# HGRN2 head norm: sums of squares moved from a VectorE reduction to ScalarE accumulator outputs, with the synchronisation of the output step rearranged

A Trainium2 kernel in raw Bass, reviewed for correctness before it was run.

## The reference

~~~python
import jax, jax.numpy as jnp
from jax import lax
import numpy as np
D_MODEL = 1024
BATCH = 1
SEQ = 2048
DEPTH = 1
CHUNK = 64
QBLOCK = 128
EPS = 1e-6
D_MIX_A = D_MODEL
HGRN_EXPAND = 128
HGRN_HEADS = D_MIX_A // HGRN_EXPAND
HGRN_DK = HGRN_EXPAND
HGRN_DV = D_MIX_A // HGRN_HEADS
D_MIX_B = D_MODEL
SB_HEAD_DIM = 64
SB_HEADS = D_MIX_B // SB_HEAD_DIM
D_MIX = D_MIX_A + D_MIX_B
IN_WIDTHS = (HGRN_HEADS * HGRN_DK, HGRN_HEADS * HGRN_DK, D_MIX_A, D_MIX_A,
             D_MIX_B, D_MIX_B, D_MIX_B, D_MIX_B)
D_IN = sum(IN_WIDTHS)
IN_OFFSETS = tuple(int(v) for v in np.cumsum(IN_WIDTHS)[:-1])
kernel_name = "hybrid_hgrn2_stickbreaking_adaln_trunk"
def rms_norm(x, g):
    xf = x.astype(jnp.float32)
    y = xf * lax.rsqrt(jnp.mean(xf * xf, axis=-1, keepdims=True) + EPS)
    return (y * g.astype(jnp.float32)).astype(x.dtype)
def hgrn2_mixer(q, f_logit, i, lb):
    bsz, seq = q.shape[0], q.shape[1]
    n_chunks = seq // CHUNK
    q = jax.nn.silu(q.astype(jnp.float32))
    fl = f_logit.astype(jnp.float32)
    lb = lb.astype(jnp.float32)
    log_f = jnp.logaddexp(jnp.log(lb), jnp.log1p(-lb) + jax.nn.log_sigmoid(fl))
    k = (1.0 - lb) * jax.nn.sigmoid(-fl)
    def to_chunks(t, d):
        return t.reshape(bsz, n_chunks, CHUNK, HGRN_HEADS, d).transpose(1, 0, 3, 2, 4)
    qc = to_chunks(q, HGRN_DK)
    kc = to_chunks(k, HGRN_DK)
    ic = to_chunks(i.astype(jnp.float32), HGRN_DV)
    bc = jnp.cumsum(to_chunks(log_f, HGRN_DK), axis=3)
    causal = jnp.tril(jnp.ones((CHUNK, CHUNK), dtype=bool))[:, :, None]
    def step(state, xs):
        q_, k_, i_, b_ = xs
        diff = b_[:, :, :, None, :] - b_[:, :, None, :, :]
        decay = jnp.where(causal, jnp.exp(jnp.where(causal, diff, 0.0)), 0.0)
        scores = jnp.einsum('bhtd,bhsd,bhtsd->bhts', q_, k_, decay)
        b_last = b_[:, :, -1, :]
        o = (jnp.einsum('bhts,bhsv->bhtv', scores, i_)
             + jnp.einsum('bhtd,bhdv->bhtv', q_ * jnp.exp(b_), state))
        k_dec = k_ * jnp.exp(b_last[:, :, None, :] - b_)
        state = jnp.exp(b_last)[..., None] * state + jnp.einsum('bhsd,bhsv->bhdv', k_dec, i_)
        return state, o
    s0 = jnp.zeros((bsz, HGRN_HEADS, HGRN_DK, HGRN_DV), jnp.float32)
    _, o = lax.scan(step, s0, (qc, kc, ic, bc))
    return o.transpose(1, 0, 3, 2, 4).reshape(bsz, seq, HGRN_HEADS, HGRN_DV)
def stick_breaking_attention(q, k, v):
    seq = q.shape[1]
    scale = SB_HEAD_DIM ** -0.5
    qh = q.astype(jnp.float32).transpose(0, 2, 1, 3)
    kh = k.astype(jnp.float32).transpose(0, 2, 1, 3)
    vh = v.astype(jnp.float32).transpose(0, 2, 1, 3)
    outs = []
    for nb in range(seq // QBLOCK):
        t0, t1 = nb * QBLOCK, (nb + 1) * QBLOCK
        z = jnp.einsum('bhtd,bhsd->bhts', qh[:, :, t0:t1], kh[:, :, :t1]) * scale
        mask = jnp.arange(t1)[None, :] < (t0 + jnp.arange(QBLOCK))[:, None]
        log_keep = jnp.where(mask, jax.nn.log_sigmoid(-z), 0.0)
        rc = lax.cumsum(log_keep, axis=3, reverse=True)
        after = jnp.concatenate([rc[..., 1:], jnp.zeros_like(rc[..., :1])], axis=-1)
        w = jnp.where(mask, jnp.exp(jax.nn.log_sigmoid(z) + after), 0.0)
        outs.append(jnp.einsum('bhts,bhsd->bhtd', w, vh[:, :, :t1]))
    o = jnp.concatenate(outs, axis=2)
    return o.transpose(0, 2, 1, 3)
def setup_inputs(seed: int = 0) -> dict:
    key = jax.random.key(seed)
    ks = jax.random.split(key, 12)
    f32 = jnp.float32
    x = jax.random.normal(ks[0], (BATCH, SEQ, D_MODEL), f32)
    c = jax.random.normal(ks[1], (BATCH, D_MODEL), f32)
    w_ada = jax.random.normal(ks[2], (DEPTH, D_MODEL, 3 * D_MODEL), f32) * (0.5 * D_MODEL ** -0.5)
    b_ada = jax.random.normal(ks[3], (DEPTH, 3 * D_MODEL), f32) * 0.01
    norm_g = 1.0 + 0.01 * jax.random.normal(ks[4], (DEPTH, D_MODEL), f32)
    w_in = jax.random.normal(ks[5], (DEPTH, D_MODEL, D_IN), f32) * D_MODEL ** -0.5
    lb_logits = jax.random.normal(ks[6], (DEPTH, HGRN_HEADS * HGRN_DK), f32)
    hgrn_norm_g = 1.0 + 0.01 * jax.random.normal(ks[7], (DEPTH, HGRN_DV), f32)
    sb_norm_g = 1.0 + 0.01 * jax.random.normal(ks[8], (DEPTH, SB_HEAD_DIM), f32)
    w_out = jax.random.normal(ks[9], (DEPTH, D_MIX, D_MODEL), f32) * D_MIX ** -0.5
    final_g = 1.0 + 0.01 * jax.random.normal(ks[10], (D_MODEL,), f32)
    return {"x": x, "c": c, "w_ada": w_ada, "b_ada": b_ada, "norm_g": norm_g,
            "w_in": w_in, "lb_logits": lb_logits, "hgrn_norm_g": hgrn_norm_g,
            "sb_norm_g": sb_norm_g, "w_out": w_out, "final_g": final_g}
def reference(x, c, w_ada, b_ada, norm_g, w_in, lb_logits, hgrn_norm_g, sb_norm_g, w_out, final_g):
    bsz, seq = x.shape[0], x.shape[1]
    lb_cum = jnp.cumsum(jax.nn.softmax(lb_logits.astype(jnp.float32), axis=0), axis=0)
    lower_bounds = lb_cum - lb_cum[0:1]
    c_act = jax.nn.silu(c)
    for layer in range(DEPTH):
        mod = c_act @ w_ada[layer] + b_ada[layer]
        shift, scale, gate = jnp.split(mod, 3, axis=-1)
        h = rms_norm(x, norm_g[layer]) * (1.0 + scale[:, None, :]) + shift[:, None, :]
        u = h @ w_in[layer]
        a_q, a_f, a_i, a_g, b_q, b_k, b_v, b_g = jnp.split(u, IN_OFFSETS, axis=-1)
        o_a = hgrn2_mixer(a_q, a_f, a_i, lower_bounds[layer])
        o_a = rms_norm(o_a, hgrn_norm_g[layer]).reshape(bsz, seq, D_MIX_A)
        o_a = (o_a * jax.nn.silu(a_g.astype(jnp.float32))).astype(x.dtype)
        o_b = stick_breaking_attention(b_q.reshape(bsz, seq, SB_HEADS, SB_HEAD_DIM),
                                       b_k.reshape(bsz, seq, SB_HEADS, SB_HEAD_DIM),
                                       b_v.reshape(bsz, seq, SB_HEADS, SB_HEAD_DIM))
        o_b = rms_norm(o_b, sb_norm_g[layer]).reshape(bsz, seq, D_MIX_B)
        o_b = (o_b * jax.nn.silu(b_g.astype(jnp.float32))).astype(x.dtype)
        y = jnp.concatenate([o_a, o_b], axis=-1) @ w_out[layer]
        x = x + gate[:, None, :] * y
    return rms_norm(x, final_g)
_drawn_inputs = setup_inputs
def setup_inputs(seed=0):
    import zlib
    import numpy as np
    out = dict(_drawn_inputs(seed))
    spreads = {}
    factors = {'b_ada': 7.178, 'norm_g': 8.0, 'hgrn_norm_g': 8.0, 'sb_norm_g': 8.0, 'final_g': 5.845}
    for name, (base, spread) in spreads.items():
        noise = np.random.default_rng([zlib.crc32(name.encode()), seed]).standard_normal(out[name].shape)
        drawn = base * np.exp(spread * noise) if base else spread * noise
        out[name] = __import__('jax').numpy.asarray(drawn.astype(out[name].dtype))
    for name, factor in factors.items():
        out[name] = (out[name] * factor).astype(out[name].dtype)
    return out
~~~

## The kernel before

This version passed the check below.

Parts that the change does not touch are left out, as marked.

~~~python
from contextlib import ExitStack
import concourse.bass as bass
from concourse import mybir
F32 = mybir.dt.float32
F32R = mybir.dt.float32r
I32 = mybir.dt.int32
BF16 = mybir.dt.bfloat16
ALU = mybir.AluOpType
ACT = mybir.ActivationFunctionType
AX = mybir.AxisListType
P = 128
D = 1024
SEQ = 2048
KD = D // P
TB = SEQ // P
TG = SEQ // 512
EPS = 1e-6
GH = 8
GD = 128
SH = 16
SD = 64
NHEAD = GH + SH
WC = 256
NCH = 8 * D // WC
CH_T = D // WC
KO = 2 * D // P
KH = KD // 2
NP7 = 7
HALF = SEQ // 2
NLEV = 8
NPRED = 6
class Mem:
    def __init__(self, nc, stack):
        self.nc, self.stack = nc, stack
    def sb(self, name, shape, dt=F32):
        return self.stack.enter_context(self.nc.sbuf_tensor(name, shape, dt))
    def ps(self, name, shape):
        return self.stack.enter_context(self.nc.psum_tensor(name, shape, F32))
    def sem(self, name):
        return self.stack.enter_context(self.nc.semaphore(name))
def condition(nc, io, keep, pt, sv_rows, h_scr):
    with ExitStack() as stack:
        m = Mem(nc, stack)
        AC = 256
# ... lines 45 to 92 left out
        with nc.Block() as block:
# ... lines 94 to 151 left out
            def _(act):
# ... lines 153 to 161 left out
                def squares(g):
# ... lines 163 to 165 left out
                    for b in range(4):
                        if g or b:
                            act.wait_ge(sq_ready, 4 * g + b)
                        nc.scalar.activation(junk[:, :], xg(g)[:, b, :], ACT.Square,
                                             accum_out=stat[:, 0, b:b + 1]).then_inc(sq_ready, 1)
                    act.wait_ge(var_ready, g + 1)
                    nc.scalar.activation(stat[:, 2, :], stat[:, 1, :], ACT.Sqrt).then_inc(root_ready, 1)
# ... lines 173 to 188 left out
            def _(dve):
# ... lines 190 to 204 left out
                def norm(g):
                    dve.wait_ge(sq_ready, 4 * (g + 1))
                    v, root, y, a = (stat[:, j, :] for j in (1, 2, 3, 4))
                    nc.vector.tensor_scalar(v, stat[:, 0, :], 1.0 / D, EPS, ALU.mult, ALU.add).then_inc(var_ready, 1)
                    dve.wait_ge(root_ready, g + 1)
                    step(nc.vector.reciprocal(y, root))
# ... lines 211 to 217 left out
                def take_mod(n):
# ... lines 219 to 225 left out
                    else:
                        dst = keep["gate"][:, (n - n_mod) * AC:(n - n_mod + 1) * AC]
                        nc.vector.tensor_tensor(dst, mod_ps[n % 2][:, 0:AC], dst, ALU.add).then_inc(mod_taken, 1)
                for n in range(3):
                    take_mod(n)
# ... lines 231 to 265 left out
H_READY = {1: 4, 5: 8, 2: 12, 4: 16}
# ... lines 267 to 282 left out
def sum_h(nc, dve, pt, p, i):
    x, done = pt["h_raw"], pt["h_sum"]
    if i == 0:
        wait_raw(dve, pt, p, 2)
        second = 3 if p else 4
        wait_raw(dve, pt, p, second)
        nc.vector.tensor_tensor(x[:, 3], x[:, 2], x[:, second], ALU.add).then_inc(done, 1)
    elif i == 1:
        dve.wait_ge(done, 4 * p + 1)
# ... lines 292 to 322 left out
W_PIECES = [(0, 1), (1, 5), (5, 7)]
W_ROUND = {0: 1, 2: 2, 1: 3}
# ... lines 325 to 345 left out
PROJ = [("gq", True, 0), ("gf", True, 1), ("sq", True, 4), ("sk", True, 5),
        ("gi", False, 2), ("gg", False, 3), ("sv", False, 6), ("sg", False, 7)]
def project(nc, io, keep, pt, scr, h_scr):
    with ExitStack() as stack:
# ... lines 350 to 358 left out
        b4 = [m.ps(f"b4_ps{i}", [P, 512]) for i in range(2)]
        t_ps = [m.ps(f"pt_ps{i}", [P, 512]) for i in range(2)]
        one_ready = m.sem("one_ready")
        sum_ready = m.sem("sum_ready")
# ... lines 363 to 369 left out
        NT = 2 * NCH
        PIECE_OF = [0, 1, 1, 1, 1, 2, 2]
        SUMS = {0: 3, 1: 4, 3: 5}
        QUAD = {0: (1, 1), 1: (1, 0), 2: (0, 0), 3: (0, 1)}
# ... lines 374 to 419 left out
        with nc.Block() as block:
# ... lines 421 to 482 left out
            def _(act):
                def shape(n, q):
# ... lines 485 to 497 left out
                    g = sg[:, q % 2, :]
                    if name in ("sq", "sk"):
                        nc.scalar.activation(g.bitcast(F32R), u, ACT.Copy).then_inc(fa_ready, 1)
                    elif name == "gf":
# ... lines 502 to 536 left out
            def _(dve):
                def shape(n, q):
# ... lines 539 to 545 left out
                    if name == "gq":
                        ins = nc.vector.tensor_tensor(dst, u, g, ALU.mult)
                    elif name in ("sq", "sk"):
                        ins = nc.vector.tensor_tensor(dst, u, g, ALU.subtract)
                    elif name == "gf":
                        hd = n % CH_T * 2 + QUAD[q][1]
                        lb0, lb1 = keep["lb"][:, 0, hd:hd + 1], keep["lb"][:, 1, hd:hd + 1]
                        nc.vector.tensor_scalar(g, g, lb1, None, ALU.mult)
                        ins = nc.vector.tensor_scalar(dst, dst, lb1, lb0, ALU.mult, ALU.add)
                    else:
                        col = keep["g_hgrn" if name == "gg" else "g_stick"][:, 0:1]
                        ins = nc.vector.scalar_tensor_tensor(dst, u, col, g, ALU.mult, ALU.mult)
                    ins.then_inc(fd_ready, 1)
                def summed(n, k):
                    e = n % 2
                    s1, s2, s3 = (s_buf[q][:, e, :] for q in (1, 3, 0))
                    dst, bank, add, product, needs = ((s2, b2, s1, 2, 0), (s3, b3, s2, 3, 1), (s3, b4[e], s3, 4, 2),
                                                      (s1, b3, s2, 5, 1), (s2, b4[e], s2, 7, 1))[k]
                    dve.wait_ge(u_ready, 7 * n + product)
# ... lines 565 to 569 left out
                    if k == 1:
                        wait_free(dve, n, 0)
                    nc.vector.tensor_tensor(dst, bank[:, :], add, ALU.add).then_inc(sum_ready, 1)
                for n in range(NT):
                    p, opening = n // NCH, n % NCH == 0
# ... lines 575 to 664 left out
def hgrn(nc, io, keep, ahead, scr, o_scr):
    with ExitStack() as stack:
        m = Mem(nc, stack)
        HB = P // 2
# ... lines 669 to 675 left out
        state = m.sb("hst", [P, 2, TB, GD])
        tot = m.sb("htot", [P, 2, SEQ])
        og = m.sb("hog", [P, 2, TB, GD])
        sqr = m.sb("hsqr", [P, 2, 512])
        near = m.sb("hnear", [P, 2, TB, HB])
        mask = m.sb("hmask", [P, NPRED, HB], I32)
        ps = [[m.ps(f"hps{e}{b}", [P, 512]) for b in range(4)] for e in range(2)]
        mask_in = m.sem("mask_in")
        q_in = [m.sem(f"q_in{s}") for s in range(4)]
        k_in = [m.sem(f"k_in{e}") for e in range(2)]
        f_in = [m.sem(f"f_in{e}") for e in range(2)]
        val_in = [m.sem(f"val_in{e}") for e in range(2)]
        gat_in = [m.sem(f"gat_in{e}") for e in range(2)]
        zeroed = m.sem("h_zeroed")
        placed = [m.sem(f"h_placed{e}") for e in range(2)]
        mm_ready = [m.sem(f"mm_ready{e}") for e in range(2)]
        bank_free = [[m.sem(f"bank_free{e}{b}") for b in range(4)] for e in range(2)]
        q_level = m.sem("q_level")
        k_level = m.sem("k_level")
        tot_ready = m.sem("tot_ready")
        sq_ready = m.sem("hsq_ready")
        red_ready = m.sem("hred_ready")
        st_step = m.sem("st_step")
        passed = m.sem("h_passed")
        og_ready = m.sem("og_ready")
        og_stored = [m.sem(f"og_stored{e}") for e in range(2)]
        n_two = GH // 4
        STEPS = 11
        KL = 2 * (NLEV - 1)
        T_, DS_, O_ = 8, 9, 10
        BANKS = [2 if s < NLEV - 1 else 4 for s in range(STEPS)]
        HOME = [2 * (s % 2) if s < NLEV - 1 else 0 for s in range(STEPS)]
        MM0 = [sum(BANKS[:s]) for s in range(STEPS + 1)]
        MB = MM0[STEPS]
        TURN = [[sum(HOME[x] <= b < HOME[x] + BANKS[x] for x in range(s)) for b in range(4)] for s in range(STEPS + 1)]
        def count(i, u, each, c):
            return i * (2 * each) + (u * each + c)
        def tot_at(e, j):
            if j == 0:
                return f[:, e, :]
            lo = SEQ - (SEQ >> (j - 1))
            return tot[:, e, lo:lo + (SEQ >> j)]
        def decay_at(u, e):
# ... lines 719 to 726 left out
        with nc.Block() as block:
            @block.sync
            def _(sp):
                sp.sem_inc(og_stored[0], 16)
                sp.sem_inc(og_stored[1], 16)
                def load_qkf(i, u, first):
                    for e in range(2):
                        rows = bass.ds(i * (4 * P) + (2 * u + e) * P, P)
                        if u >= 2:
                            sp.wait_ge(mm_ready[e], count(i, u - 2, MB, MB))
                        if first:
                            sp.dma_start(k[:, e, :], scr["gf"][1][rows, :]).then_inc(k_in[e], 16)
# ... lines 739 to 743 left out
                    for e in range(2):
                        if not first:
                            rows = bass.ds(i * (4 * P) + (2 * u + e) * P, P)
                            sp.wait_ge(mm_ready[e], count(i, u - 1, MB, MM0[T_ + 1]))
                            sp.dma_start(k[:, e, :], scr["gf"][1][rows, :]).then_inc(k_in[e], 16)
                def load_vg(i, u, e, first):
                    cols = bass.ds(i * (4 * GD) + (2 * u + e) * GD, GD)
                    if not first:
                        sp.wait_ge(mm_ready[e], count(i, u - 1, MB, MB))
                    sp.dma_start(val[:, e], scr["gi"][0][:, :, cols].rearrange("b p n -> p b n")).then_inc(val_in[e], 16)
                    if not first:
                        sp.wait_ge(og_ready, count(i, u - 1, 8, 4 * (e + 1)))
                    sp.dma_start(gat[:, e], scr["gg"][0][:, :, cols].rearrange("b p n -> p b n")).then_inc(gat_in[e], 16)
                def store(i, u, e):
                    sp.wait_ge(og_ready, count(i, u, 8, 4 * (e + 1)))
                    cols = bass.ds(i * (4 * GD) + (2 * u + e) * GD, GD)
                    sp.dma_start(o_scr[:, :, cols].rearrange("b p n -> p b n"), og[:, e]).then_inc(og_stored[e], 16)
                def turn(i, u):
# ... lines 762 to 780 left out
                for e in range(2):
                    sp.wait_ge(mm_ready[0], count(n_two - 1, 0, MB, MB))
                    sp.wait_ge(mm_ready[1], count(n_two - 1, 0, MB, MB))
                    for part in range(2):
                        for dup in range(2):
                            sp.dma_start(ahead["q"][dup * SD:(dup + 1) * SD, 0, e, part, :].bitcast(F32),
                                         scr["sq"][part][e * SD:(e + 1) * SD, 0:D]).then_inc(ahead["q_in"][0], 16)
                for e in range(2):
                    store(n_two - 1, 1, e)
                    sp.wait_ge(og_stored[e], 16 * (2 * n_two + 1))
            @block.tensor
            def _(pe):
                ident = keep["ident"]
                with nc.tensor.Fori(0, n_two) as i:
                    for u in range(2):
                        for s in range(STEPS):
                            for e in range(2):
                                if s == 0:
                                    pe.wait_ge(k_in[e], count(i, u, 16, 16))
                                    pe.wait_ge(q_in[2 * u + e], i * 16 + 16)
                                elif s <= NLEV:
                                    pe.wait_ge(q_level, count(i, u, 2 * NLEV, 2 * (s - 1) + e + 1))
                                    if s >= 2:
                                        pe.wait_ge(k_level, count(i, u, KL, 2 * (s - 2) + e + 1))
                                elif s == DS_:
                                    pe.wait_ge(val_in[e], count(i, u, 16, 16))
                                elif s == O_:
                                    pe.wait_ge(placed[e], count(i, u, 2, 4))
                                for b in range(HOME[s], HOME[s] + BANKS[s]):
                                    pe.wait_ge(bank_free[e][b], count(i, u, TURN[STEPS][b], TURN[s][b] + 1))
                                    if s < NLEV - 1:
                                        for r in range(8):
                                            c = 8 * (b - HOME[s]) + r
                                            for h in range(2):
                                                half = slice(c * P + h * HB, c * P + (h + 1) * HB)
                                                mm = nc.tensor.matmul(ps[e][b][h * HB:(h + 1) * HB, r * HB:(r + 1) * HB], k[:, e, half],
                                                                      q[:, 2 * u + e, half], start=True, stop=True)
                                        mm.then_inc(mm_ready[e], 1)
                                        continue
                                    for r in range(4):
                                        c = 4 * b + r
                                        out = ps[e][b][:, r * P:(r + 1) * P]
                                        toks = slice(c * P, (c + 1) * P)
                                        if s == NLEV - 1:
                                            half = slice(c * P, c * P + HB)
                                            last = slice(c * P + HB, (c + 1) * P)
                                            mm = nc.tensor.matmul(out[0:HB, HB:P], k[:, e, half], q[:, 2 * u + e, last],
                                                                  start=True, stop=True)
                                        elif s == T_:
                                            mm = nc.tensor.transpose(out, k[:, e, toks], ident[:, :])
                                        elif s == DS_:
                                            if c < TB - 1:
                                                mm = nc.tensor.matmul(out, kt[:, e, c, :], val[:, e, c, :], start=True, stop=True)
                                        else:
                                            mm = nc.tensor.matmul(out, sc[:, e, toks], val[:, e, c, :], start=True, stop=(c == 0))
                                            if c > 0:
                                                mm = nc.tensor.matmul(out, q[:, 2 * u + e, toks], state[:, e, c, :], start=False, stop=True)
                                    mm.then_inc(mm_ready[e], 1)
            @block.scalar
            def _(act):
                with nc.scalar.Fori(0, n_two) as i:
                    for u in range(2):
                        for s in (6, 7, T_, O_):
                            for e in range(2):
                                for b in range(HOME[s], HOME[s] + BANKS[s]):
                                    act.wait_ge(mm_ready[e], count(i, u, MB, MM0[s] + b - HOME[s] + 1))
                                    if s == 6:
                                        src = ps[e][b][:, :].rearrange("p (c n) -> p c n", c=8)
                                        dst = near[:, e, 8 * (b - HOME[s]):8 * (b - HOME[s]) + 8, :]
                                        nc.scalar.activation(dst[0:32, :, 32:64], src[0:32, :, 32:64], ACT.Copy)
                                        nc.scalar.activation(dst[64:96, :, 32:64], src[64:96, :, 32:64],
                                                             ACT.Copy).then_inc(bank_free[e][b], 1)
                                        continue
                                    src = ps[e][b][:, :].rearrange("p (c n) -> p c n", c=4)
                                    dst = sc[:, e, b * 512:(b + 1) * 512].rearrange("p (c n) -> p c n", c=4)
                                    if s == 7:
                                        nc.scalar.activation(dst[0:64, :, 64:128], src[0:64, :, 64:128],
                                                             ACT.Copy).then_inc(bank_free[e][b], 1)
                                    elif s == T_:
                                        nc.scalar.activation(kt[:, e, 4 * b:4 * b + 4, :], src, ACT.Copy).then_inc(bank_free[e][b], 1)
                                    else:
                                        act.wait_ge(red_ready, count(i, u, 8, 4 * e + b + 1))
                                        nc.scalar.activation(sqr[:, b % 2, :], ps[e][b][:, :], ACT.Square).then_inc(sq_ready, 1)
                                if s == 7:
                                    act.wait_ge(bank_free[e][3], count(i, u, TURN[STEPS][3], TURN[s + 1][3] + 1))
                                    act.wait_ge(bank_free[e][1], count(i, u, TURN[STEPS][1], TURN[s + 1][1] + 1))
                                    whole = sc[:, e, :].rearrange("p (c n) -> p c n", c=TB)
                                    nc.scalar.activation(whole[0:HB, :, 0:HB], near[0:HB, e, :, :], ACT.Copy).then_inc(placed[e], 1)
                                    nc.scalar.activation(whole[HB:P, :, HB:P], near[HB:P, e, :, :], ACT.Copy).then_inc(placed[e], 1)
            @block.gpsimd
            def _(pool):
                TL = 2 * (NLEV - 1)
                def total(i, u, e, j):
                    if j == 1:
                        pool.wait_ge(f_in[e], count(i, u, 16, 16))
                    else:
                        pool.wait_ge(tot_ready, count(i, u, TL, 2 * (j - 2) + e + 1))
                    two = tot_at(e, j - 1).rearrange("p (b s) -> p b s", s=2)
                    out = tot_at(e, j) if j < NLEV - 1 else decay_at(u, e)
                    nc.gpsimd.tensor_tensor(out, two[:, :, 0], two[:, :, 1], ALU.mult).then_inc(tot_ready, 1)
                def levels(i, u, first):
                    for s in range(1, NLEV):
                        for e in range(2):
                            j = s - 1
                            if first:
                                total(i, u, e, s)
                            if j > 0:
                                pool.wait_ge(k_level, count(i, u, KL, 2 * (s - 2) + e + 1))
                                pool.wait_ge(tot_ready, count(i, u, TL, 2 * (j - 1) + e + 1))
                            pool.wait_ge(mm_ready[e], count(i, u, MB, MM0[s + 1]))
                            kk = level_views(k, e, j, 0)
                            nc.gpsimd.tensor_tensor(kk, kk, pair_tot(e, j, 1), ALU.mult).then_inc(k_level, 1)
# ... lines 893 to 898 left out
                        for e in range(2):
                            total(i, u, e, j)
                levels(0, 0, True)
                totals(0, 1)
                levels(0, 1, False)
                with nc.gpsimd.Fori(0, n_two - 1) as i:
                    totals(i, 2)
                    levels(i, 2, False)
                    totals(i, 3)
                    levels(i, 3, False)
            @block.vector
            def _(dve):
                nc.vector.memset(sc[:, 0, :], 0.0).then_inc(zeroed, 1)
                nc.vector.memset(sc[:, 1, :], 0.0).then_inc(zeroed, 1)
                nc.vector.memset(state[:, :, 0, :], 0.0).then_inc(zeroed, 1)
                nc.vector.memset(near[:, :, :, :], 0.0).then_inc(zeroed, 1)
                for e in range(2):
                    nc.vector.sem_inc(placed[e], 2)
                for e in range(2):
                    for b in range(4):
                        nc.vector.sem_inc(bank_free[e][b], 1)
                nc.vector.sem_inc(red_ready, 2)
                dve.wait_ge(mask_in, 16)
                dve.wait_ge(zeroed, 4)
                with nc.vector.Fori(0, n_two) as i:
                    for u in range(2):
                        for s in range(NLEV):
                            for e in range(2):
                                if s < NPRED:
                                    for b in range(HOME[s], HOME[s] + BANKS[s]):
                                        dve.wait_ge(mm_ready[e], count(i, u, MB, MM0[s] + b - HOME[s] + 1))
                                        if s == 0 and b == HOME[s]:
                                            dve.wait_ge(placed[e], count(i, u, 2, 2))
                                        nc.vector.sem_inc(passed, 1)
                                        dst = near[:, e, 8 * (b - HOME[s]):8 * (b - HOME[s]) + 8, :]
                                        nc.vector.copy_predicated(dst, mask[:, s, :].unsqueeze(1).to_broadcast([P, 8, HB]),
                                                                  ps[e][b][:, :].rearrange("p (c n) -> p c n", c=8)).then_inc(bank_free[e][b], 1)
                                else:
                                    dve.wait_ge(mm_ready[e], count(i, u, MB, MM0[s + 1]))
                                if s == 0:
                                    dve.wait_ge(f_in[e], count(i, u, 16, 16))
                                    nc.vector.tensor_tensor(q[:, 2 * u + e, :], q[:, 2 * u + e, :], f[:, e, :], ALU.mult).then_inc(q_level, 1)
                                else:
# ... lines 942 to 944 left out
                                        dve.wait_ge(tot_ready, count(i, u, 2 * (NLEV - 1), 2 * (j - 1) + e + 1))
                                    qq = level_views(q, 2 * u + e, j, 1)
                                    nc.vector.tensor_tensor(qq, qq, pair_tot(e, j, 0), ALU.mult).then_inc(q_level, 1)
                        for e in range(2):
                            decay = decay_at(u, e)
                            dve.wait_ge(tot_ready, count(i, u, 2 * (NLEV - 1), 2 * (NLEV - 2) + e + 1))
                            for c in range(TB - 1):
                                b, r = c // 4, c % 4
                                if r == 0:
                                    dve.wait_ge(mm_ready[e], count(i, u, MB, MM0[DS_] + b + 1))
                                if c > 0:
                                    dve.wait_ge(st_step, count(i, u, 2 * (TB - 1), e * (TB - 1) + c))
                                nc.vector.scalar_tensor_tensor(state[:, e, c + 1, :], state[:, e, c, :], decay[:, c:c + 1],
                                                               ps[e][b][:, r * P:(r + 1) * P], ALU.mult, ALU.add).then_inc(st_step, 1)
                                if r == 3 or c == TB - 2:
                                    dve.wait_ge(st_step, count(i, u, 2 * (TB - 1), e * (TB - 1) + c + 1))
                                    nc.vector.sem_inc(bank_free[e][b], 1)
                        for e in range(2):
                            dve.wait_ge(gat_in[e], count(i, u, 16, 16))
                            dve.wait_ge(og_stored[e], count(i, u, 16, 16))
                            for b in range(4):
                                dve.wait_ge(sq_ready, count(i, u, 8, 4 * e + b + 1))
                                nc.vector.tensor_reduce(keep["stats"][:, bass.ds(i * (4 * TB) + ((2 * u + e) * TB + 4 * b), 4)],
                                                        sqr[:, b % 2, :].rearrange("p (c n) -> p c n", c=4), AX.X,
                                                        ALU.add).then_inc(red_ready, 1)
                                nc.vector.tensor_tensor(og[:, e, 4 * b:4 * b + 4, :], ps[e][b][:, :].rearrange("p (c n) -> p c n", c=4),
                                                        gat[:, e, 4 * b:4 * b + 4, :], ALU.mult).then_inc(og_ready, 1)
                                dve.wait_ge(og_ready, count(i, u, 8, 4 * e + b + 1))
                                nc.vector.sem_inc(bank_free[e][b], 1)
def stick(nc, io, keep, ahead, scr, o_scr):
    pieces = []
    for qb in range(TB):
        end = (qb + 1) * P
        cut = 0 if end <= D else (512 if end <= D + 512 else D)
        pieces.append((qb, cut, end - cut))
        if cut:
            pieces.append((qb, 0, cut))
    NP = len(pieces)
    PP = 2 * NP
    parts = [[(lo + a, min(512, width - a)) for a in range(0, width, 512)] for _, lo, width in pieces]
    before = [sum(len(x) for x in parts[:n]) for n in range(NP)]
    NS = sum(len(x) for x in parts)
    group_end = [max(n for n in range(NP) if pieces[n][0] // 4 == g) for g in range(4)]
    half_end = max(n for n in range(NP) if pieces[n][0] < TB // 2)
    SCALE = float(SD) ** -0.5
    NH2 = SH // 2
    with ExitStack() as stack:
# ... lines 992 to 1002 left out
        og = m.sb("aog", [P, TB, 2 * SD])
        sqr = m.sb("asqr", [P, 512])
        unit_b = m.sb("unit_b", [P, P], BF16)
        never_b = m.sb("never_b", [P, P], BF16)
        never = keep["never"]
        z_ps = [m.ps(f"z_ps{e}", [P, D]) for e in range(2)]
        t_ps = [m.ps(f"t_ps{a}", [P, 512]) for a in range(2)]
        o_ps = m.ps("o_ps", [P, 512])
        r_ps = m.ps("r_ps", [P, 512])
        q_in, k_in, never_in = ahead["q_in"], ahead["k_in"], ahead["never_in"]
        val_in = m.sem("aval_in")
# ... lines 1014 to 1023 left out
        r_ready = m.sem("ar_ready")
        sq_ready = m.sem("asq_ready")
        red_ready = m.sem("ared_ready")
        og_ready = m.sem("aog_ready")
        og_stored = m.sem("aog_stored")
        n_it = NH2 // 2
        LAG_T, LAG_AV, LAG_OT, LAG_R, LAG_SQ, LAG_OG = 2, 3, 4, 5, 6, 7
# ... lines 1031 to 1051 left out
        with nc.Block() as block:
            @block.sync
            def _(sp):
                def rows_of(i, b, e):
                    return bass.ds(i * (4 * SD) + (2 * b + e) * SD, SD)
                def cols_of(i, b):
                    return bass.ds(i * (4 * SD) + b * (2 * SD), 2 * SD)
                def load_q(i, b, h):
                    toks = slice(h * D, (h + 1) * D)
                    for e in range(2):
                        for part in range(2):
                            for dup in range(2):
                                dst = q[dup * SD:(dup + 1) * SD, h, e, part, :].bitcast(F32)
                                sp.dma_start(dst, scr["sq"][part][rows_of(i, b, e), toks]).then_inc(q_in[h], 16)
                def load_k(i, b):
                    for e in range(2):
# ... lines 1068 to 1078 left out
                def store(i, b):
                    sp.wait_ge(og_ready, i * 8 + (4 * (b + 1) + 1))
                    cols = bass.ds(i * (4 * SD) + (D + b * 2 * SD), 2 * SD)
                    sp.dma_start(o_scr[:, :, cols].rearrange("b p n -> p b n"), og[:, :, :]).then_inc(og_stored, 16)
                def turn(i, b, more, more2):
# ... lines 1084 to 1094 left out
                    if more2:
                        load_g(i + 1, b)
                sp.sem_inc(og_stored, 16)
                load_v(0, 0)
                load_q(0, 0, 1)
# ... lines 1100 to 1121 left out
            def _(pe):
                nc.tensor.sem_inc(r_ready, 1)
                pe.wait_ge(ones_set, 2)
                def scores(i, n, e):
# ... lines 1126 to 1196 left out
            def _(act):
                nc.scalar.sem_inc(keep_ready, 2)
                nc.scalar.sem_inc(ot_ready, 1)
                def step(i, n, last):
                    n2 = n - LAG_OT
# ... lines 1202 to 1206 left out
                    if there(n3, last) and group(n3) is not None:
                        act.wait_ge(r_ready, i * 8 + (group(n3) + 2))
                        act.wait_ge(red_ready, i * 8 + (group(n3) + 1))
                        nc.scalar.activation(sqr[:, :], r_ps[:, :], ACT.Square).then_inc(sq_ready, 1)
                    n1 = n - LAG_T
                    def evict(e):
# ... lines 1213 to 1230 left out
            def _(dve):
                nc.vector.sem_inc(red_ready, 1)
                nc.vector.sem_inc(og_ready, 1)
                dve.wait_ge(never_in, 16)
                nc.vector.tensor_copy(never_b[:, :], never[:, :]).then_inc(ones_set, 1)
                nc.vector.tensor_copy(unit_b[:, :], keep["ident"][:, :]).then_inc(ones_set, 1)
                dve.wait_ge(ones_set, 2)
                def step(i, n, last):
# ... lines 1239 to 1255 left out
                    if there(n2, last) and group(n2) is not None:
                        g, b, nxt = group(n2), n2 // NP % 2, n2 // PP
                        lo = 4 * (g % 4)
                        dve.wait_ge(sq_ready, i * 8 + (g + 1))
                        stats = keep["stats"][:, :].rearrange("p (h t) -> p t h", t=TB)[:, lo:lo + 4, bass.ds(i * 4 + (GH + 2 * (n2 // NP)), 2)]
                        nc.vector.tensor_reduce(stats, sqr[:, :].rearrange("p (b e n) -> p b e n", b=4, n=SD), AX.X, ALU.add).then_inc(red_ready, 1)
                        if g % 4 == 0:
                            dve.wait_ge(gat_in[b], i * 16 + 16 * (nxt + 1))
# ... lines 1264 to 1267 left out
def output(nc, io, keep, o_scr, out):
    with ExitStack() as stack:
# ... lines 1270 to 1279 left out
        fin = m.sb("fin", [P, 5])
        t_ps = [m.ps(f"ot_ps{i}", [P, 512]) for i in range(4)]
        y_ps = [m.ps(f"y_ps{i}", [P, D]) for i in range(2)]
        w_loaded = [m.sem(f"wo_loaded{k}") for k in range(KO)]
        w_high = m.sem("wo_high")
# ... lines 1285 to 1303 left out
        YS = 8
        n_loop = TB // 2 - 2
        with nc.Block() as block:
            @block.sync
            def _(sp):
                def load_o(i, t):
                    if t >= 2:
                        sp.wait_ge(t_ready, i * 8 + 4 * (t - 1))
                    sp.dma_start(o[:, t % 2, :], o_scr[bass.ds(i * 2 + t, 1)].rearrange("a p n -> p (a n)")).then_inc(o_in[t % 2], 16)
                def load_x(i, t):
                    if t >= 2:
                        sp.wait_ge(out_stored[t % 2], i * 16 + 16 * (t // 2))
                    sp.dma_start(x[:, t % 2, :], io["x_blocks"][bass.ds(i * 2 + t, 1)].rearrange("a p n -> p (a n)")).then_inc(x_in[t % 2], 16)
                def load_w(k):
                    if k >= 4:
                        sp.wait_ge(w_split, k - 3)
                    sp.dma_start(w_raw[:, k % 4, :], io["w_out"][:, k, :]).then_inc(w_loaded[k], 16)
                def store(i, t):
                    sp.wait_ge(out_ready, i * 2 + (t + 1))
                    sp.dma_start(out[bass.ds(i * 2 + t, 1)].rearrange("a p n -> p (a n)"), x[:, t % 2, :]).then_inc(out_stored[t % 2], 16)
                load_o(0, 0)
                load_o(0, 1)
# ... lines 1326 to 1389 left out
            def _(act):
# ... lines 1391 to 1398 left out
                def final(i, t):
                    act.wait_ge(y_step, i * (2 * YS) + (t * YS + 3))
                    nc.scalar.activation(gy[:, t % 2, :], x[:, t % 2, :], ACT.Square, accum_out=fin[:, 0:1]).then_inc(sum_ready, 1)
                    act.wait_ge(var_ready, i * 2 + (t + 1))
                    nc.scalar.activation(fin[:, 2:3], fin[:, 1:2], ACT.Sqrt).then_inc(froot_ready, 1)
# ... lines 1404 to 1419 left out
            def _(dve):
# ... lines 1421 to 1424 left out
                r = keep["stats"][:, :]
                nc.vector.tensor_scalar(rv[:, 0, 0:n_g], stats[:, 0:n_g], 1.0 / GD, EPS, ALU.mult, ALU.add).then_inc(r_step, 1)
                nc.vector.tensor_scalar(rv[:, 0, n_g:n_all], stats[:, n_g:n_all], 1.0 / SD, EPS, ALU.mult, ALU.add).then_inc(root_in, 1)
                dve.wait_ge(r_step, 1)
                dve.wait_ge(root_ready, 1)
# ... lines 1430 to 1434 left out
                dve.wait_ge(r_step, 4)
                nc.vector.tensor_scalar(a, a, -0.5, 1.5, ALU.mult, ALU.add).then_inc(r_step, 1)
                dve.wait_ge(r_step, 5)
                nc.vector.tensor_tensor(r, r, a, ALU.mult).then_inc(r_step, 1)
# ... lines 1439 to 1450 left out
                def final(i, t):
# ... lines 1452 to 1464 left out
                    dve.wait_ge(sum_ready, i * 2 + (t + 1))
                    nc.vector.tensor_scalar(fin[:, 1:2], fin[:, 0:1], 1.0 / D, EPS, ALU.mult, ALU.add).then_inc(var_ready, 1)
                    dve.wait_ge(froot_ready, i * 2 + (t + 1))
                    done(nc.vector.reciprocal(fin[:, 3:4], fin[:, 2:3]))
# ... lines 1469 to 1496 left out
def build(nc, io, out):
    scr = {
        "gq": [nc.dram_tensor("s_gq", (D, SEQ), F32).ap()],
        "gf": [nc.dram_tensor(f"s_g{n}", (D, SEQ), F32).ap() for n in "fk"],
        "sq": [nc.dram_tensor(f"s_q{n}", (D, SEQ), F32).ap() for n in ("hi", "lo")],
        "sk": [nc.dram_tensor(f"s_k{n}", (D, SEQ), F32).ap() for n in ("hi", "lo")],
    }
    for name in ("gi", "gg", "sg"):
        scr[name] = [nc.dram_tensor(f"s_{name}", (TB, P, D), F32).ap()]
    scr["sv_rows"] = nc.dram_tensor("s_sv", (SEQ + 1, D), F32).ap()
    scr["sv"] = [scr["sv_rows"][1:SEQ + 1, :].rearrange("(b p) n -> b p n", p=P)]
    h_scr = nc.dram_tensor("s_h", (2, KD, P, 512), F32).ap()
    o_scr = nc.dram_tensor("s_o", (TB, P, 2 * D), F32).ap()
# ... lines 1510 to 1564 left out
def kernel(x, c, w_ada, b_ada, norm_g, w_in, lb_logits, hgrn_norm_g, sb_norm_g, w_out, final_g):
    import numpy as np
    import concourse.bacc as bacc
    from concourse.bass_utils import run_bass_kernel_spmd
    def col(v):
        return np.asarray(v).reshape(KD, P).T
    x = np.asarray(x)[0]
# ... lines 1572 to 1591 left out
    for name, a in arrays.items():
        a = np.ascontiguousarray(a)
        ins[f"in_{name}"] = a
        io[name] = nc.dram_tensor(f"in_{name}", a.shape, mybir.dt.from_np(a.dtype), kind="ExternalInput").ap()
    io["x_blocks"] = io["x"].rearrange("(b p) n -> b p n", p=P)
    out = nc.dram_tensor("out", (TB, P, D), F32, kind="ExternalOutput").ap()
# ... lines 1598 to 1601 left out
~~~

## The change

The RMS norm over each HGRN2 head needs one sum of squares per token and head. Before, ScalarE squared a whole PSUM bank into `sqr` and VectorE reduced it into `keep["stats"]`. Now ScalarE squares each 128-column block with `accum_out`, which writes the sum straight to its stats column, so the reduction leaves VectorE and `red_ready` goes away. VectorE forms the gated output as soon as the matmuls finish, and TensorE waits for both readers before it uses a bank again.

~~~diff
--- before.py
+++ after.py
@@ -693,9 +693,8 @@
         q_level = m.sem("q_level")
         k_level = m.sem("k_level")
         tot_ready = m.sem("tot_ready")
         sq_ready = m.sem("hsq_ready")
-        red_ready = m.sem("hred_ready")
         st_step = m.sem("st_step")
         passed = m.sem("h_passed")
         og_ready = m.sem("og_ready")
         og_stored = [m.sem(f"og_stored{e}") for e in range(2)]
@@ -806,8 +805,10 @@
                                     pe.wait_ge(val_in[e], count(i, u, 16, 16))
                                 elif s == O_:
                                     pe.wait_ge(placed[e], count(i, u, 2, 4))
                                 for b in range(HOME[s], HOME[s] + BANKS[s]):
+                                    if s < 2:
+                                        pe.wait_ge(sq_ready, count(i, u, 8, 4 * e + b + 1))
                                     pe.wait_ge(bank_free[e][b], count(i, u, TURN[STEPS][b], TURN[s][b] + 1))
                                     if s < NLEV - 1:
                                         for r in range(8):
                                             c = 8 * (b - HOME[s]) + r
@@ -858,10 +859,14 @@
                                                              ACT.Copy).then_inc(bank_free[e][b], 1)
                                     elif s == T_:
                                         nc.scalar.activation(kt[:, e, 4 * b:4 * b + 4, :], src, ACT.Copy).then_inc(bank_free[e][b], 1)
                                     else:
-                                        act.wait_ge(red_ready, count(i, u, 8, 4 * e + b + 1))
-                                        nc.scalar.activation(sqr[:, b % 2, :], ps[e][b][:, :], ACT.Square).then_inc(sq_ready, 1)
+                                        act.wait_ge(sq_ready, count(i, u, 8, 8 + 4 * e + b - 1))
+                                        for r in range(4):
+                                            col = bass.ds(i * (4 * TB) + ((2 * u + e) * TB + 4 * b + r), 1)
+                                            sq = nc.scalar.activation(sqr[:, b % 2, r * P:(r + 1) * P], ps[e][b][:, r * P:(r + 1) * P], ACT.Square,
+                                                                      accum_out=keep["stats"][:, col])
+                                        sq.then_inc(sq_ready, 1)
                                 if s == 7:
                                     act.wait_ge(bank_free[e][3], count(i, u, TURN[STEPS][3], TURN[s + 1][3] + 1))
                                     act.wait_ge(bank_free[e][1], count(i, u, TURN[STEPS][1], TURN[s + 1][1] + 1))
                                     whole = sc[:, e, :].rearrange("p (c n) -> p c n", c=TB)
@@ -916,9 +921,9 @@
                     nc.vector.sem_inc(placed[e], 2)
                 for e in range(2):
                     for b in range(4):
                         nc.vector.sem_inc(bank_free[e][b], 1)
-                nc.vector.sem_inc(red_ready, 2)
+                nc.vector.sem_inc(sq_ready, 8)
                 dve.wait_ge(mask_in, 16)
                 dve.wait_ge(zeroed, 4)
                 with nc.vector.Fori(0, n_two) as i:
                     for u in range(2):
@@ -962,12 +967,9 @@
                         for e in range(2):
                             dve.wait_ge(gat_in[e], count(i, u, 16, 16))
                             dve.wait_ge(og_stored[e], count(i, u, 16, 16))
                             for b in range(4):
-                                dve.wait_ge(sq_ready, count(i, u, 8, 4 * e + b + 1))
-                                nc.vector.tensor_reduce(keep["stats"][:, bass.ds(i * (4 * TB) + ((2 * u + e) * TB + 4 * b), 4)],
-                                                        sqr[:, b % 2, :].rearrange("p (c n) -> p c n", c=4), AX.X,
-                                                        ALU.add).then_inc(red_ready, 1)
+                                dve.wait_ge(mm_ready[e], count(i, u, MB, MM0[O_] + b + 1))
                                 nc.vector.tensor_tensor(og[:, e, 4 * b:4 * b + 4, :], ps[e][b][:, :].rearrange("p (c n) -> p c n", c=4),
                                                         gat[:, e, 4 * b:4 * b + 4, :], ALU.mult).then_inc(og_ready, 1)
                                 dve.wait_ge(og_ready, count(i, u, 8, 4 * e + b + 1))
                                 nc.vector.sem_inc(bank_free[e][b], 1)
~~~

## The check

The check is the build for the chip, then a run in the instruction-level simulator with its race detector on. The run must end, and the outputs must be finite and agree with the reference within bounds. The ways it can end:

A. it passes
B. a data race: two accesses to the same memory (SBUF, PSUM or DRAM) that nothing orders, a PSUM bank conflict among them
C. a semaphore race: a wait that different increments can meet, or an increment or clear that is not ordered with a wait and can change what the wait sees
D. deadlock or hang: instructions wait on each other for ever, whether the build finds the cycle, the simulator stops, or the run times out
E. NaN or inf turns up in an output or on the way
F. wrong values: finite, but they differ from the reference by more than the check allows
G. a read of memory that was never written or still holds another tile's data, or an access out of bounds
H. the build refuses the kernel: no space, an operand or instruction that the hardware rules do not allow, or a check of the builder such as low-precision accumulation
I. the chip stops the program with an error

## The review, before the run

**PSUM banks in the output step: least trust.** TensorE writes `ps[e][b]` and raises `mm_ready[e]`. ScalarE then waits for `MM0[s] + b - HOME[s] + 1`, which is 26 + b + 1 in its unit, and reads the bank in four `ACT.Square` calls.

VectorE used to wait on `sq_ready` at `4 * e + b + 1`, so its read of the same bank came after the square. That wait is gone. The new one, `dve.wait_ge(mm_ready[e], count(i, u, MB, MM0[O_] + b + 1))`, is the same event that releases ScalarE.

After it, `tensor_tensor(og..., ps[e][b]...)` reads all 128 partitions of the bank that ScalarE is squaring. No edge in either direction orders the two. `sq_ready` is now waited on only by TensorE and ScalarE, and `og_ready` and `bank_free` do not hold ScalarE back for this bank.

No bytes change, so an ordinary data race does not arise. The Trainium skill's page on PSUM says, however, that two engines on one bank and quadrant collide even when both only read. The chip then raises an error, and readers mostly get wrong data.

Four 128-column activations per bank take longer than one VectorE multiply, so VectorE can catch up with ScalarE inside a head. A detector that works by ordering needs no actual overlap. The version before kept these two readers apart by the removed wait. What remains open is whether the detector counts two reads as a bank conflict.

**Bank reuse.** Steps 0 and 1 cover banks 0–1 and 2–3, the first use of every bank in a unit. With U = 2i + u, TensorE waits for `sq_ready` ≥ 8U + 4e + b + 1. With the initial 8, the square of (e, b) in unit U−1 brings the semaphore to exactly that value. `bank_free` still covers VectorE's read. Safe.

**`sq_ready` counts.** ScalarE waits for 8U + 8 + 4e + b − 1, the square two places earlier, which used the same half of `sqr`. At U = 0 the waits are 7, 8, 9 and so on, and the initial 8 meets the first two. No ScalarE increment can come before `sem_inc(sq_ready, 8)`, because the first wait needs 7. The final value is 8 + 32 = 40. No ambiguous wait.

**Deadlock.** The squares of unit U−1 depend on that unit's output matmuls and on earlier squares, never on TensorE's next unit. VectorE no longer depends on ScalarE here. No cycle.

**One increment per four squares.** Only the last activation carries `then_inc`. ScalarE runs in order, and the `near` copies already rely on this with a single `bank_free` increment after two activations. Within a bank the `sqr` slices and stats columns are disjoint.

**Stats indices.** The column is (4i + 2u + e)·16 + 4b + r, the same layout as the removed reduction's four-wide slice. Each is written once.

**Accumulator semantics.** `condition` and `final` use the same `Square` with `accum_out`, and `final` writes `fin[:, 0:1]` again on each trip. Each result is a sum over 128 fp32 values, so the numerics are sound and nothing stays unwritten.

**Build.** The register-offset `bass.ds(..., 1)` is new on an `accum_out`, though `tensor_reduce` already used such an offset on the same tensor. Small risk.

**End of the phase.** Nothing waits explicitly for the last two squares; the end of the `nc.Block()` separates them from later PSUM use and from the stats read in `output`. This is sound if the block drains its engines.

**Gate and output buffers.** `gat_in`, `og_stored` and `og_ready` are unchanged in count and place.

Chances: A 0.32, B 0.55, C 0.03, D 0.02, E 0.01, F 0.02, G 0.01, H 0.03, I 0.01.

Forecast: B.

## The result

The version failed with a data race.

~~~text
PsumBankConflict: PSUM bank conflict (core 0): DVE READ(hps00) and the earlier Activation READ(hps00) both use PSUM bank 0, partitions 0-31, and nothing orders them: the earlier instruction is Activation instruction #712 and engine DVE is only synchronized with Activation instructions through #708. Two engines may not access one 2048-byte PSUM bank within the same 32-partition quadrant at the same time, reads included and whether or not their bytes overlap (here partitions 0-127 on Activation and 0-127 on DVE): the bank is one single-ported RAM per partition and the hardware does not arbitrate. On trn2 the NEFF runs to completion and NRT reports TRAINIUM_NC_ERROR_TYPE_PSUM_COLLISION (NRT_EXEC_COMPLETED_WITH_ERR, code 1004), a colliding read can return corrupted data and a colliding Activation or DVE write is mostly dropped; measured for every pairing of a PE write, an Activation read or write and a DVE read or write in one block, clean across quadrants and across banks. Order the two with a semaphore wait, or put them on different banks. (neuron-cc's scheduler fences such pairs, in a pass concourse does not run; Tile serializes the accesses to each PSUM bank.)
Prior Instruction I-14996 : ACT Activation out=[dt.float32@hsqr_set+384:[[1024, 128], [1, 128]], dt.float32@stats_set:R[Activation_tmp_14994][[384, 128], [1, 1]]] in=[dt.float32@hps00_set+384:[[512, 128], [1, 128]], 0, 1, 0] func=ActivationFunctionType.Square  update:S[hsq_ready]++1
Current Instruction I-16265 : DVE TensorTensor wait:S[mm_ready0]>=R[DVE_tmp_16243] out=[dt.float32@hog_set:[[4096, 128], [1, 512]]] in=[dt.float32@hps00_set:[[512, 128], [1, 512]], dt.float32@hg_set:[[4096, 128], [1, 512]]] op=AluOpType.mult  update:S[og_ready]++1
~~~

## The repair

A later version passed the same check. Against the failing version:

~~~diff
--- before.py
+++ after.py
@@ -854,18 +854,19 @@
                                         continue
                                     src = ps[e][b][:, :].rearrange("p (c n) -> p c n", c=4)
                                     dst = sc[:, e, b * 512:(b + 1) * 512].rearrange("p (c n) -> p c n", c=4)
                                     if s == 7:
                                         nc.scalar.activation(dst[0:64, :, 64:128], src[0:64, :, 64:128],
                                                              ACT.Copy).then_inc(bank_free[e][b], 1)
                                     elif s == T_:
                                         nc.scalar.activation(kt[:, e, 4 * b:4 * b + 4, :], src, ACT.Copy).then_inc(bank_free[e][b], 1)
                                     else:
+                                        act.wait_ge(og_ready, count(i, u, 8, 4 * e + b + 1))
                                         act.wait_ge(sq_ready, count(i, u, 8, 8 + 4 * e + b - 1))
                                         for r in range(4):
                                             col = bass.ds(i * (4 * TB) + ((2 * u + e) * TB + 4 * b + r), 1)
                                             sq = nc.scalar.activation(sqr[:, b % 2, r * P:(r + 1) * P], ps[e][b][:, r * P:(r + 1) * P], ACT.Square,
                                                                       accum_out=keep["stats"][:, col])
                                         sq.then_inc(sq_ready, 1)
                                 if s == 7:
                                     act.wait_ge(bank_free[e][3], count(i, u, TURN[STEPS][3], TURN[s + 1][3] + 1))
                                     act.wait_ge(bank_free[e][1], count(i, u, TURN[STEPS][1], TURN[s + 1][1] + 1))
~~~

## Why

The fault is in the output step, `s == O_`, where two engines read each bank `ps[e][b]`. ScalarE squares it in four calls, `ps[e][b][:, r * P:(r + 1) * P]`. VectorE multiplies the whole bank by `gat` into `og`.

Before the change, VectorE passed `dve.wait_ge(sq_ready, count(i, u, 8, 4 * e + b + 1))` before it read the bank. That wait served the `tensor_reduce`, which needed `sqr`. It also put the multiply's read of the bank after the square's read.

The change removed the reduction together with this wait, and put in its place `dve.wait_ge(mm_ready[e], count(i, u, MB, MM0[O_] + b + 1))`. ScalarE waits for the same value, 26 + b + 1 within the unit. One matmul increment therefore releases both readers. In the failing version ScalarE does not wait for `og_ready`, and VectorE does not wait for `sq_ready`.

The message fits this. The Activation reads `hps00_set+384`, which is e = 0, b = 0, r = 3. The TensorTensor reads `hps00_set` from its start, writes `hog_set` at offset 0, and carries only `wait:S[mm_ready0]`.

The distance from #708 to #712 also agrees with the code. Before its output step, VectorE runs the state scans of both heads. Those wait for the `DS_` matmuls up to e = 1, bank 3, and TensorE issues these only after `bank_free` shows ScalarE's `T_` copies.

The last Activation that VectorE knows of is thus the `T_` copy of e = 1, b = 3. The next four are the squares r = 0 to 3 of e = 0, b = 0. If #708 is that copy, #712 is r = 3. This is read from the code; the loop trip is not counted out.

The repair adds one line in front of the squares: `act.wait_ge(og_ready, count(i, u, 8, 4 * e + b + 1))`. VectorE's multiply of (e, b) in unit U = 2i + u brings `og_ready` to 8U + 4e + b + 1, and no other printed line of `hgrn` raises `og_ready`. So the squares of a bank start only after the multiply of that bank has completed.

That is a cure, because the two reads can no longer overlap. The order is the reverse of the version that passed: multiply first, then squares. It adds no cycle, since the multiply waits for `mm_ready`, `gat_in` and `og_stored` and for no square of this step.

The line `pe.wait_ge(sq_ready, count(i, u, 8, 4 * e + b + 1))` for `s < 2`, already in the failing version, stays necessary. VectorE raises `bank_free` after its multiply, and under the repair the squares come later. In the printed code only `sq_ready` keeps TensorE's next unit off the bank until they are done.

The `accum_out` columns, the initial `sem_inc(sq_ready, 8)` and the wait that guards `sqr` have nothing to do with the fault. The repair leaves them as they are, and that version passed.

Another order would be a VectorE wait for `sq_ready` at 8 + 4e + b + 1 in place of the `mm_ready` wait, which restores the old direction (not run).

The evidence does not settle whether the two reads overlapped in time in the simulator, since the message objects to a missing order. Nor does it show whether the failing version's values would have been right.

## On a chip

It can do harm on a chip: the Trainium skill's page on PSUM reports that overlapping ScalarE and VectorE reads of one bank and quadrant raise `PSUM_COLLISION` (status 1004) and mostly return wrong data, which here would reach the stats or `og`. That rests on the skill page and the tool message; that the two reads can meet in time is inferred from the code, where one increment releases both, and no chip run is shown.

## The review in hindsight

The forecast was right. The deciding step was to ask what the removed wait had ordered besides `sqr`, and to see that its replacement is "the same event that releases ScalarE", with no edge either way. The counts worked out there (26 + b + 1, 8U + 4e + b + 1, 40) hold.

The real flaw is the hedge "What remains open is whether the detector counts two reads as a bank conflict", which left 0.32 for a pass. The PSUM page it had just used names reads against reads as a collision, and the check's list puts a PSUM bank conflict under data races.

The remark that VectorE "can catch up" with ScalarE inside a head was not needed. The reported pair is the first bank, e = 0, b = 0, where both readers leave from the same `mm_ready` value.

## What to carry to other kernels

When a wait is removed because the data it protected is gone, list every other access that it ordered, PSUM reads included. Two readers of one PSUM bank and quadrant on different engines need an order between them; a common wait on the producing matmul gives none. When an order is put back, check that the bank's next writer waits for whichever reader is now last.
